# Row-to-partition mapping: the last row group taken as 128 consecutive rows, with labels, gather indices, loads and outputs split to match

A Trainium2 kernel in Tile, reviewed for correctness before it was run.

## The reference

~~~python
import numpy as np
def setup_inputs():
    batch, seq, vocab = 16, 512, 32000
    return {
        "logits": np.random.randn(batch, seq, vocab).astype(np.float32),
        "labels": np.random.randint(0, vocab, (batch, seq)).astype(np.int32),
    }
def reference(logits: np.ndarray, labels: np.ndarray) -> np.ndarray:
    batch, seq, vocab = logits.shape
    logits_max = np.max(logits, axis=-1, keepdims=True)
    log_sum_exp = np.log(np.sum(np.exp(logits - logits_max), axis=-1)) + logits_max.squeeze(-1)
    log_probs = logits - log_sum_exp[..., np.newaxis]
    loss = -log_probs[np.arange(batch)[:, None], np.arange(seq), labels]
    return loss.astype(np.float32)
import numpy as _np_drawn
_drawn = setup_inputs
def setup_inputs():
    _np_drawn.random.seed(163923130)
    return _drawn()
~~~

## The kernel before

This version passed the check below.

~~~python
from contextlib import ExitStack
import concourse.bass as bass
import concourse.tile as tile
from concourse import bass_utils, mybir
from concourse._compat import with_exitstack
from concourse.masks import make_identity
FP32 = mybir.dt.float32
I32 = mybir.dt.int32
EXP = mybir.ActivationFunctionType.Exp
LN = mybir.ActivationFunctionType.Ln
ALU = mybir.AluOpType
X = mybir.AxisListType.X
@with_exitstack
def kernel_body(
    ctx: ExitStack,
    tc: tile.TileContext,
    logits: bass.AP,
    labels: bass.AP,
    out: bass.AP,
):
    nc = tc.nc
    B, S, V = logits.shape
    P = 128
    G = B * S // P
    W = 16000
    lg = logits.rearrange("b s v -> (b s) v")
    lg_pg = lg.rearrange("(p g) v -> p g v", g=G)
    labels_pg = labels.rearrange("b s -> (b s)").rearrange("(p g) -> p g", g=G)
    out_pg = out.rearrange("b s -> (b s)").rearrange("(p g) -> p g", g=G)
    loads = []
    def plan(g, widths_by_buffer, order):
        n_buffers = 1 + max((l[1] for l in loads), default=-1)
        for b, i in order:
            ws = widths_by_buffer[b]
            loads.append((g, n_buffers + b, sum(ws[:i]), ws[i]))
    for g in range(G - 2):
        plan(g, [[W], [W]], [(0, 0), (1, 0)])
    b = loads[-1][1] + 1
    for g, i, at, n in [
        (G - 2, 0, 0, 11904), (G - 2, 1, 0, 11072), (G - 2, 2, 0, 9024),
        (G - 1, 3, 0, 8704), (G - 1, 2, 9024, 6400), (G - 1, 3, 8704, 4608),
        (G - 1, 4, 0, 3392), (G - 1, 3, 13312, 2496), (G - 1, 4, 3392, 1856), (G - 1, 4, 5248, 1408),
        (G - 1, 4, 6656, 1088), (G - 1, 4, 7744, 832), (G - 1, 4, 8576, 704), (G - 1, 4, 9280, 512),
    ]:
        loads.append((g, b + i, at, n))
    assert sum(l[3] for l in loads) == G * V and all(l[2] % 64 == l[3] % 64 == 0 for l in loads)
    ends = ctx.enter_context(tc.tile_pool(name="ends", bufs=1))
    ends.tile([P, 96], FP32, name="unused")
    data = ctx.enter_context(tc.tile_pool(name="data", bufs=1))
    persist = ctx.enter_context(tc.tile_pool(name="persist", bufs=1))
    NI = 48
    gathered = [0, G - 3, G - 2, G - 1]
    picked = [g for g in range(G) if g not in gathered]
    NB = 10
    assert len(picked) % NB == 0
    labs64 = persist.tile([P, G], mybir.dt.int64)
    labs32 = labs64[:].bitcast(I32).rearrange("p (g two) -> p g two", two=2)[:, :, 0]
    idx = persist.tile([P, G], I32)
    lab_logit = persist.tile([P, G], FP32)
    part16 = persist.tile([P, 1], I32)
    part16f = persist.tile([P, 1], FP32)
    mine = persist.tile([P, 3], FP32)
    mine_at = persist.tile([P, 3], FP32)
    at_entry = persist.tile([P, 1], FP32)
    entries = persist.tile([P, NI], FP32)
    one_hot = persist.tile([P, NI], mybir.dt.int32)
    clamped = persist.tile([P, 2, G], FP32)
    lists = persist.tile([P, G, 2, 4], mybir.dt.uint16)
    own = persist.tile([P, NB * 2, NI], FP32)
    found = persist.tile([P, 2, G], FP32)
    in_first = persist.tile([P, G], mybir.dt.int32)
    picks = ctx.enter_context(tc.tile_pool(name="picks", bufs=2))
    K = 11
    G_DVE = 60
    psum = ctx.enter_context(tc.tile_pool(name="psum", bufs=1, space=bass.MemoryType.PSUM))
    sums = persist.tile([P, G - 1, 3], FP32)
    sums_last = psum.tile([P, 8, 512], FP32, tag="sums_last", name="sums_last")
    turns = -(-(K - 1) // 7)
    place_last = [(k % 7, k // 7) for k in range(K - 1)] + [(7, 0)]
    odds = persist.tile([P, 1], FP32)
    totals = persist.tile([P, G - 1], FP32)
    logsum = persist.tile([P, G - 1], FP32)
    res = persist.tile([P, G - 1], FP32)
    partial = persist.tile([P, 1], FP32)
    res_last = persist.tile([P, 1], FP32)
    ctx.enter_context(tc.manual_schedule())
    nc.scalar.preload_act_table_set("natural_log_exp_and_others")
    nc.scalar.dma_start(out=labs64[:], in_=labels_pg)
    nc.vector.memset(sums[:], 0.0)
    nc.vector.memset(sums_last[:, :, 0:turns], 0.0)
    nc.gpsimd.iota(idx[:], pattern=[[V, G]], base=0, channel_multiplier=G * V)
    nc.gpsimd.tensor_tensor(out=idx[:], in0=idx[:], in1=labs32, op=ALU.add)
    nc.gpsimd.iota(part16[:], pattern=[[0, 1]], base=0, channel_multiplier=1)
    nc.gpsimd.iota(entries[:], pattern=[[1, NI]], base=0, channel_multiplier=0, allow_small_or_imprecise_dtypes=True)
    for g in gathered:
        nc.gpsimd.indirect_dma_start(
            out=lab_logit[:, g:g + 1],
            out_offset=None,
            in_=lg,
            in_offset=bass.IndirectOffsetOnAxis(ap=idx[:, g:g + 1], axis=1),
        )
    nc.vector.tensor_single_scalar(out=part16[:], in_=part16[:], scalar=15, op=ALU.bitwise_and)
    nc.vector.tensor_copy(out=part16f[:], in_=part16[:])
    for q in range(3):
        nc.vector.tensor_scalar(
            out=mine[:, q:q + 1], in0=part16f[:], scalar1=4.0 * q, scalar2=None, op0=ALU.add
        )
    for n in (12.0, 6.0):
        nc.vector.tensor_scalar(
            out=mine_at[:], in0=mine[:], scalar1=n, scalar2=n, op0=ALU.is_ge, op1=ALU.mult
        )
        nc.vector.tensor_tensor(out=mine[:], in0=mine[:], in1=mine_at[:], op=ALU.subtract)
    nc.vector.tensor_scalar(out=mine[:], in0=mine[:], scalar1=4.0, scalar2=None, op0=ALU.is_ge)
    for q in range(3):
        nc.vector.tensor_scalar(
            out=mine_at[:, q:q + 1], in0=mine[:, q:q + 1], scalar1=16.0 * q, scalar2=None, op0=ALU.mult
        )
    nc.vector.reduce_sum(out=at_entry[:], in_=mine_at[:], axis=X)
    nc.vector.tensor_tensor(out=at_entry[:], in0=at_entry[:], in1=part16f[:], op=ALU.add)
    nc.vector.tensor_scalar(
        out=one_hot[:], in0=entries[:], scalar1=at_entry[:], scalar2=None, op0=ALU.is_equal
    )
    nc.vector.tensor_scalar(
        out=clamped[:, 0, :], in0=labs32, scalar1=float(W - 1), scalar2=None, op0=ALU.min
    )
    nc.vector.tensor_scalar(
        out=clamped[:, 1, :], in0=labs32, scalar1=float(-W), scalar2=0.0, op0=ALU.add, op1=ALU.max
    )
    nc.vector.tensor_scalar(
        out=in_first[:], in0=labs32, scalar1=float(W), scalar2=None, op0=ALU.is_lt
    )
    for h in range(2):
        for q in range(3):
            nc.vector.tensor_scalar(
                out=lists[:, :, h, q], in0=clamped[:, h, :], scalar1=mine[:, q:q + 1], scalar2=None, op0=ALU.mult
            )
    nc.vector.memset(own[:], 0.0)
    buffers = {}
    col = {}
    n_exp = {}
    first_in = [tc.alloc_semaphore(f"first{i}_in") for i in range(3)]
    count_in = [0, 0, 0]
    spaces = [data.tile([P, W], FP32, tag=f"t{i}", name=f"t{i}") for i in range(3)]
    def exp(g, ap):
        k = n_exp.get(g, 0)
        n_exp[g] = k + 1
        if g < G - 1:
            s = sums[:, g, k:k + 1]
        else:
            bank, at = place_last[k]
            s = sums_last[:, bank, at:at + 1]
        if 0 < g < G_DVE:
            e = nc.scalar.activation(out=ap, in_=ap, func=EXP)
            nc.vector.reduce_sum(out=s, in_=ap, axis=X)
            return e
        return nc.scalar.activation(out=ap, in_=ap, func=EXP, accum_out=s)
    for j, (g, b, at, n) in enumerate(loads):
        if b not in buffers:
            buffers[b] = spaces[b % 3]
        t = buffers[b]
        c0 = col.get(g, 0)
        col[g] = c0 + n
        load = nc.sync.dma_start(out=t[:, at:at + n], in_=lg_pg[:, g, c0:c0 + n])
        if at == 0:
            count_in[b % 3] += 16
            loaded = (first_in[b % 3], count_in[b % 3])
        else:
            loaded = (tc.alloc_semaphore(f"load{j}_in"), 16)
        load.then_inc(loaded[0], 16)
        tc.no_tile_sem_insts.add(load.ins.name)
        users = []
        if g in picked:
            h = c0 // W
            i = picked.index(g) % NB
            if h == 0 and i == 0:
                pk = picks.tile([P, NB * 2, NI], FP32, tag="pk", name="pk")
            pick = nc.gpsimd.indirect_copy(
                out=pk[:, 2 * i + h, :], data=t[:], idxs=lists[:, g, h, 0:3], i_know_this_is_slow=True
            )
            users.append(pick)
        users.append(exp(g, t[:, at:at + n]))
        users[0]._wait_ge(*loaded)
        tc.add_to_no_dep_group(f"load{j}", load.ins)
        tc.declare_no_dep(users[0].ins, load.ins, reason="waits for the load's own semaphore")
        tc.declare_fence(users[0].ins, group=f"load{j}")
        if g in picked and h == 1 and i == NB - 1:
            nc.vector.copy_predicated(own[:], one_hot[:].unsqueeze(1).to_broadcast([P, NB * 2, NI]), pk[:])
            nc.vector.reduce_sum(
                out=found[:, :, g - NB + 1:g + 1].rearrange("p h g -> p g h"),
                in_=own[:].rearrange("p (g h) n -> p g h n", h=2),
                axis=X,
            )
        left = len(loads) - 1 - j
        if left == K:
            nc.vector.reduce_sum(out=totals[:], in_=sums[:], axis=X)
            lo, hi = picked[0], picked[-1] + 1
            nc.vector.tensor_copy(out=lab_logit[:, lo:hi], in_=found[:, 1, lo:hi])
            nc.vector.copy_predicated(lab_logit[:, lo:hi], in_first[:, lo:hi], found[:, 0, lo:hi])
            nc.scalar.activation(out=logsum[:], in_=totals[:], func=LN)
            nc.scalar.activation(out=odds[:], in_=lab_logit[:, G - 1:G], func=EXP, scale=-1.0)
            nc.vector.tensor_tensor(out=res[:], in0=logsum[:], in1=lab_logit[:, 0:G - 1], op=ALU.subtract)
        if left == 1:
            nc.vector.reduce_sum(out=partial[:], in_=sums_last[:, 0:7, 0:turns], axis=mybir.AxisListType.XY)
            nc.vector.tensor_tensor(out=partial[:], in0=partial[:], in1=odds[:], op=ALU.mult)
    assert n_exp[G - 1] == K
    nc.sync.dma_start(out=out_pg[:, 0:G - 1], in_=res[:])
    nc.scalar.activation(out=res_last[:], in_=sums_last[:, 7, 0:1], func=LN, scale=odds[:], bias=partial[:])
    nc.sync.dma_start(out=out_pg[:, G - 1:G], in_=res_last[:])
_INS = ['logits', 'labels']
_OUTS = [((16, 512), 'float32')]
def kernel(**inputs):
    import numpy as _np
    import concourse.bacc as _bacc
    import concourse.tile as _tile
    from concourse import mybir as _mybir
    from concourse.bass_utils import run_bass_kernel_spmd as _run
    nc = _bacc.Bacc("TRN2", target_bir_lowering=False, num_devices=1)
    arrays, args = {}, []
    for name in _INS:
        a = _np.ascontiguousarray(inputs[name])
        if a.dtype.kind in "iu":
            a = a.astype(_np.int64)
        arrays[f"in_{name}_dram"] = a
        args.append(nc.dram_tensor(f"in_{name}_dram", a.shape, _mybir.dt.from_np(a.dtype), kind="ExternalInput").ap())
    for i, (shape, dtype) in enumerate(_OUTS):
        dt = _mybir.dt.from_np(_np.dtype(dtype))
        args.append(nc.dram_tensor(f"out_{i}_dram", shape, dt, kind="ExternalOutput").ap())
    with _tile.TileContext(nc) as tc:
        kernel_body(tc, *args)
    r = _run(nc, [arrays], core_ids=[0])
    got = tuple(r.results[0][f"out_{i}_dram"] for i in range(len(_OUTS)))
    return got[0]
~~~

## The change

The first 63 row groups keep the partition-major layout, now with 63 rows per partition over the first 8064 rows. The final group becomes the last 128 consecutive rows, one per partition. Labels, gather indices, logits loads and both output stores are split the same way. The last store then writes one contiguous 512-byte stretch of DRAM instead of 128 scattered words.

~~~diff
--- before.py
+++ after.py
@@ -23,11 +23,16 @@
     P = 128
     G = B * S // P
     W = 16000
     lg = logits.rearrange("b s v -> (b s) v")
-    lg_pg = lg.rearrange("(p g) v -> p g v", g=G)
-    labels_pg = labels.rearrange("b s -> (b s)").rearrange("(p g) -> p g", g=G)
-    out_pg = out.rearrange("b s -> (b s)").rearrange("(p g) -> p g", g=G)
+    R = P * (G - 1)
+    lg_pg = lg[0:R, :].rearrange("(p g) v -> p g v", g=G - 1)
+    lg_last = lg[R:, :]
+    def split(x):
+        x = x.rearrange("b s -> (b s)")
+        return x[0:R].rearrange("(p g) -> p g", g=G - 1), x[R:].rearrange("(p g) -> p g", g=1)
+    labels_pg, labels_last = split(labels)
+    out_pg, out_last = split(out)
     loads = []
     def plan(g, widths_by_buffer, order):
         n_buffers = 1 + max((l[1] for l in loads), default=-1)
         for b, i in order:
@@ -84,12 +89,14 @@
     partial = persist.tile([P, 1], FP32)
     res_last = persist.tile([P, 1], FP32)
     ctx.enter_context(tc.manual_schedule())
     nc.scalar.preload_act_table_set("natural_log_exp_and_others")
-    nc.scalar.dma_start(out=labs64[:], in_=labels_pg)
+    nc.scalar.dma_start(out=labs64[:, 0:G - 1], in_=labels_pg)
+    nc.scalar.dma_start(out=labs64[:, G - 1:G], in_=labels_last)
     nc.vector.memset(sums[:], 0.0)
     nc.vector.memset(sums_last[:, :, 0:turns], 0.0)
-    nc.gpsimd.iota(idx[:], pattern=[[V, G]], base=0, channel_multiplier=G * V)
+    nc.gpsimd.iota(idx[:, 0:G - 1], pattern=[[V, G - 1]], base=0, channel_multiplier=(G - 1) * V)
+    nc.gpsimd.iota(idx[:, G - 1:G], pattern=[[V, 1]], base=R * V, channel_multiplier=V)
     nc.gpsimd.tensor_tensor(out=idx[:], in0=idx[:], in1=labs32, op=ALU.add)
     nc.gpsimd.iota(part16[:], pattern=[[0, 1]], base=0, channel_multiplier=1)
     nc.gpsimd.iota(entries[:], pattern=[[1, NI]], base=0, channel_multiplier=0, allow_small_or_imprecise_dtypes=True)
     for g in gathered:
@@ -159,9 +166,10 @@
             buffers[b] = spaces[b % 3]
         t = buffers[b]
         c0 = col.get(g, 0)
         col[g] = c0 + n
-        load = nc.sync.dma_start(out=t[:, at:at + n], in_=lg_pg[:, g, c0:c0 + n])
+        row = lg_pg[:, g, :] if g < G - 1 else lg_last
+        load = nc.sync.dma_start(out=t[:, at:at + n], in_=row[:, c0:c0 + n])
         if at == 0:
             count_in[b % 3] += 16
             loaded = (first_in[b % 3], count_in[b % 3])
         else:
@@ -202,11 +210,11 @@
         if left == 1:
             nc.vector.reduce_sum(out=partial[:], in_=sums_last[:, 0:7, 0:turns], axis=mybir.AxisListType.XY)
             nc.vector.tensor_tensor(out=partial[:], in0=partial[:], in1=odds[:], op=ALU.mult)
     assert n_exp[G - 1] == K
-    nc.sync.dma_start(out=out_pg[:, 0:G - 1], in_=res[:])
+    nc.sync.dma_start(out=out_pg, in_=res[:])
     nc.scalar.activation(out=res_last[:], in_=sums_last[:, 7, 0:1], func=LN, scale=odds[:], bias=partial[:])
-    nc.sync.dma_start(out=out_pg[:, G - 1:G], in_=res_last[:])
+    nc.sync.dma_start(out=out_last, in_=res_last[:])
 _INS = ['logits', 'labels']
 _OUTS = [((16, 512), 'float32')]
 def kernel(**inputs):
     import numpy as _np
~~~

## The check

The check is the build for the chip, then a run in the instruction-level simulator with its race detector on. The run must end, and the outputs must be finite and agree with the reference within bounds. The ways it can end:

A. it passes
B. a data race: two accesses to the same memory (SBUF, PSUM or DRAM) that nothing orders, a PSUM bank conflict among them
C. a semaphore race: a wait that different increments can meet, or an increment or clear that is not ordered with a wait and can change what the wait sees
D. deadlock or hang: instructions wait on each other for ever, whether the build finds the cycle, the simulator stops, or the run times out
E. NaN or inf turns up in an output or on the way
F. wrong values: finite, but they differ from the reference by more than the check allows
G. a read of memory that was never written or still holds another tile's data, or an access out of bounds
H. the build refuses the kernel: no space, an operand or instruction that the hardware rules do not allow, or a check of the builder such as low-precision accumulation
I. the chip stops the program with an error

## The review, before the run

The change moves which DRAM row sits at (partition, group). The main risk is that one of the five users of that mapping was left on the old one.

**Mapping.** G = 64 and R = 128 × 63 = 8064.
- Logits: `lg_pg` puts row 63p + g at (p, g) for g < 63. `lg_last = lg[R:, :]` puts row 8064 + p at (p, 63).
- Labels and output: `split` gives the same pair, [128, 63] and [128, 1].
- Gather indices: the first iota gives p·63·V + g·V. The second gives R·V + p·V. Both match.
- All 8192 rows are covered once. `res` is [P, 63], which equals the shape of `out_pg`, and `res_last` is [P, 1], which equals `out_last`.

**Index range and exactness.** The new `base=R * V` is 258,048,000. The largest row start is 8191 × 32000 = 262,112,000, the same maximum as before and below 2^31. Every iota value is a multiple of 256, and divided by 256 stays near one million, so even an fp32 path would be exact. The label is added by the GpSimd int32 add, which the Trainium skill's GPSIMD page describes as exact and wrapping. The step of 32000 is unchanged, and the count of 1 has a precedent in the `part16` iota. The gather still indexes the full `lg` on axis 1, so nothing leaves the tensor.

**labs64.** Two scalar-queue DMAs now write columns 0:63 and 63:64. Together they fill the tile, so there is no uninitialised column. The readers use `labs32`, the low int32 word of each int64. In bytes, column 63 occupies 504 to 511 and the view reads 504 to 507, so the second DMA overlaps every reader. Neither DMA is in `no_tile_sem_insts`, so Tile must make the GpSimd add and the DVE `clamped` and `in_first` operations wait on both. Completion increments that mix on one semaphore would be the hazard where different ones of them can meet a wait. With two label loads and two stores on Tile's HWDGE semaphores, there are enough for one each.

**idx.** Two iotas write disjoint columns and the add reads both. All three are on GpSimd over the same partitions, and Tile tracks them.

**Load semaphores.** The `loads` list, `count_in`, `first_in` and the per-load semaphores are untouched. Each load still posts 16, and its first user still waits on that load's own value. Only the source AP changes: `row[:, c0:c0 + n]` has pitch 63·V, or V for the last group. `c0` accumulates per group to 32000. There are 128 partitions outermost on both sides, and the longest run is 64,000 bytes. The space reuse order (b % 3) is as before.

**Pick path.** `lists`, `clamped`, `in_first` and `one_hot` depend on the vocabulary index and the partition, not on the DRAM row. `picked` is groups 1 to 60 and `gathered` is 0, 61, 62 and 63, both unchanged. `lab_logit[:, G - 1:G]` for `odds` comes from the gather through the new second iota column.

**Stores.** The DRAM ranges 0 to 8063 and 8064 to 8191 are disjoint, so there is no DRAM race. The old pair was interleaved. `res` and `res_last` have their producers tracked by Tile.

**Build rules.** The new [128, 1] transfers have 8-byte and 4-byte runs. The old final store already used 4-byte runs. A size-1 trailing dimension from `g=1` has step 1 and is contiguous. Two DMA waits on one compute instruction are within what Tile ordinarily emits. No new SBUF or PSUM is allocated.

**PSUM and numerics.** `sums_last` banks, the accumulators, and the Exp and Ln sequence are untouched.

The least trusted place is the pair of label DMAs feeding one bitcast, strided view, because correct ordering there rests on Tile seeing both writers. The overlap holds whether ranges are compared in bytes or in elements. Next is the large iota `base`, should the builder limit it.

Chances: A 0.93, B 0.015, C 0.01, D 0.005, E 0.003, F 0.012, G 0.005, H 0.018, I 0.002.

Forecast: A

## The result

The version passed the check. It also gave the right result on a Trainium2 chip.

## Which parts matter

Each of these was run through the same check:

- the change without its part at lines 88 to 91 (from `nc.scalar.dma_start(out=labs64[:], in_=labels_pg)`) of the kernel before: was refused by the build ("AssertionError: in_.size() = 8064, out.size() = 8192 in_.shape = (128, 63), out.shape = (128, 64) /   line 235, in kernel: kernel_body(tc, *args) /   line 93, in kernel_body: nc.scalar.dma_start(out=labs64[:], in_=labels_pg)")
- the change without its part at lines 163 to 163 (from `load = nc.sync.dma_start(out=t[:, at:at + n], in_=lg_pg[:, g, c0:c0 + `) of the kernel before: was refused by the build ("IndexError: index 63 for dimension 1 is out of range [0, 63) for [128, 63, 32000]. Note bass does not support negative indexing. /   line 236, in kernel: kernel_body(tc, *args) /   line 170, in kernel_body: load = nc.sync.dma_start(out=t[:, at:at + n], in_=lg_pg[:, g, c0:c0 + n])")
- the change without its part at lines 206 to 208 (from `nc.sync.dma_start(out=out_pg[:, 0:G - 1], in_=res[:])`) of the kernel before: was refused by the build ("IndexError: slice (Some(63), Some(64), None) for dimension 1 is out of range [0, 63] for [128, 63] /   line 237, in kernel: kernel_body(tc, *args) /   line 216, in kernel_body: nc.sync.dma_start(out=out_pg[:, G - 1:G], in_=res_last[:])")

## Why

The version passes because every user of the row mapping moved to the new one together, and the ordering that the change relies on was kept.

**Mapping.** With G = 64, R = 128 × 63 = 8064. For g below 63, `lg_pg`, `labels_pg`, `out_pg` and the first iota all place row 63p + g at (p, g). For the last group, `lg_last`, `labels_last`, `out_last` and the second iota all place row 8064 + p at (p, 63). The two ranges meet at 8064 and cover 8192 rows once.

**What the left-out parts show.** Each of the three parts fails the build when it alone is put back.
- The old label load is refused with `in_.size() = 8064, out.size() = 8192`.
- The old logits load is refused with `index 63 for dimension 1 is out of range [0, 63)`.
- The old final store is refused because its slice 63:64 does not fit `[128, 63]`.

So these three places could not have kept the old layout unnoticed: shrinking the views to 63 groups turned a stale use into a shape error.

**The unguarded place.** The label load and the iota were put back as one part, and the label load was refused first. The old iota was therefore never tested alone (not run). By reading, it would have built: `idx` keeps its shape and the old indices stay inside `lg`. At p = 1, g = 0 it would point at row 64 while the logits come from row 63. Groups 0, 61, 62 and 63, the ones gathered through `idx`, would then have subtracted the wrong row's logit on all but one partition each (0 for the first three, 127 for group 63) and given finite wrong values.

Another slip, the second iota with `channel_multiplier=(G - 1) * V`, would reach row 8064 + 127 × 63 = 16065, past the last row 8191 (not run). The printed `base=R * V` with `channel_multiplier=V` ends at row 8191.

**Index precision.** The largest row start is 262,112,000. The sum with the label is made by `nc.gpsimd.tensor_tensor(out=idx[:], in0=idx[:], in1=labs32, op=ALU.add)`, with int32 on both inputs and the output. The Trainium skill's GPSIMD Engine Reference gives that form as exact integer addition. An add that went through fp32 would not hold every integer above 2^24 (not run).

**Label tile.** Two DMAs now fill `labs64`, columns 0:63 and 63:64. The add and the `clamped` and `in_first` operations read both through `labs32`, so each needs both loads complete. These loads are not in `no_tile_sem_insts`, so Tile supplies the waits, and the check with its race detector on accepted them. Leaving out the second load would have left column 63 unwritten (not run).

**Loads and stores.** Only the source of each logits load changed. `load.then_inc(loaded[0], 16)` and `users[0]._wait_ge(*loaded)` are as before, with the same list of loads and buffers. The two stores write DRAM rows 0 to 8063 and 8064 to 8191, which are disjoint, and each reads its own tile.

**Not settled.** The evidence does not show which semaphores Tile gave the label loads, nor whether the contiguous last store is faster.

## On a chip

A simulator pass leaves open the order in which the engines' DMA shares really land; the Trainium skill's page on DMA says that only the full completion count shows that all of them have landed. The reported run on a Trainium2 chip gave the right result, so nothing failed there. How many chip runs were made is not shown, so a rare timing fault is not excluded by that alone.

## The review in hindsight

The forecast was right. The deciding step was to list the users of the mapping and compute the row at (p, g) for each, logits, labels, indices and outputs, including the iota, whose mismatch no shape check would reveal.

Two closings were thinner than they read. "With two label loads and two stores on Tile's HWDGE semaphores, there are enough for one each" counts semaphores but does not show that Tile assigns them that way. "Two DMA waits on one compute instruction are within what Tile ordinarily emits" is stated without a line behind it. The pass bears both out only as far as no race or build error arose.

The review worked out both iotas correctly, but its closing ranking put the pair of label DMAs as the least trusted place and named the iota there only for the size of its `base`. For a change of layout, the index generator deserves the first place, since it is the user that, by reading, could have stayed stale and still built.

## What to carry to other kernels

When a change moves rows to other partitions or groups, list every user of the mapping and compute the row each assigns to the same (partition, group), at both ends of the range. Views that shrink with the layout can make stale loads and stores fail the build, as the three runs with a part left out show, but a stale use that still fits the new shape is not caught that way. Indices made by arithmetic, such as an iota feeding a gather, carry no such shape, so work them out by hand. When one load is split in two, check that the pieces cover the tile and that every reader waits for each piece it reads.
